# A change to a kernel

A Trainium2 kernel in raw Bass. Each change is traced through the code before it is run; then its result is given, and at the end why.

## The inputs

From the reference program:

~~~python
D_MODEL = 1024
BATCH = 1
SEQ = 256
DEPTH = 2
DEC_BATCH = 8
DEC_SEQ = 8
PAST_LEN = 1024
PAGE_SIZE = 128
N_A_LAYERS = DEPTH // 2
N_B_LAYERS = DEPTH - N_A_LAYERS
H_A = 8
DK_A = D_MODEL // (2 * H_A)
DV_A = D_MODEL // H_A
QK_W = H_A * DK_A
V_W = H_A * DV_A
IN_A_W = 2 * QK_W + 2 * V_W + 2 * H_A
CHUNK = 64
H_B = 8
HD_B = D_MODEL // H_B
QB_W = H_B * HD_B
BLOCK = 256
TOPK = 3
Q_BLOCK = 64
D_FF = 4 * D_MODEL
ALPHA = (2.0 * DEPTH) ** 0.25
BETA = (8.0 * DEPTH) ** -0.25
LN_EPS = 1e-5
F32 = jnp.float32
kernel_name = "yoco_mlstm_moba_decoder_step"
_drawn_inputs = setup_inputs
def setup_inputs(seed: int = 0) -> dict:
    key = jax.random.key(seed)
    ks = jax.random.split(key, 20)
    nrm = jax.random.normal
    n_pages = PAST_LEN // PAGE_SIZE
    n_used = DEC_BATCH * n_pages
    n_pool = (5 * n_used + 3) // 4
    page_table = jax.random.permutation(ks[0], n_pool)[:n_used].reshape(DEC_BATCH, n_pages).astype(jnp.int32)
    x_prompt = nrm(ks[1], (BATCH, SEQ, D_MODEL), F32)
    x_sample = nrm(ks[2], (DEC_BATCH, DEC_SEQ, D_MODEL), F32)
    state_C = 0.5 * nrm(ks[3], (N_A_LAYERS, DEC_BATCH, H_A, DK_A, DV_A), F32)
    state_n = nrm(ks[4], (N_A_LAYERS, DEC_BATCH, H_A, DK_A), F32)
    state_m = nrm(ks[5], (N_A_LAYERS, DEC_BATCH, H_A), F32)
    cache_k = nrm(ks[6], (n_pool, PAGE_SIZE, H_B, HD_B), F32)
    cache_v = nrm(ks[7], (n_pool, PAGE_SIZE, H_B, HD_B), F32)
    in_scale = jnp.concatenate([jnp.ones((2 * QK_W,), F32), jnp.full((V_W,), BETA, F32),
                                jnp.ones((V_W + 2 * H_A,), F32)]) * (D_MODEL ** -0.5)
    w_in_a = nrm(ks[8], (N_A_LAYERS, D_MODEL, IN_A_W), F32) * in_scale
    b_gate_a = jnp.concatenate([0.1 * nrm(ks[9], (N_A_LAYERS, H_A), F32),
                                3.0 + jax.random.uniform(ks[10], (N_A_LAYERS, H_A), F32, 0.0, 3.0)], axis=-1)
    w_out_a = nrm(ks[11], (N_A_LAYERS, V_W, D_MODEL), F32) * (V_W ** -0.5 * BETA)
    w_q_b = nrm(ks[12], (N_B_LAYERS, D_MODEL, QB_W), F32) * (D_MODEL ** -0.5)
    w_out_b = nrm(ks[13], (N_B_LAYERS, QB_W, D_MODEL), F32) * (QB_W ** -0.5 * BETA)
    kv_scale = jnp.concatenate([jnp.ones((QB_W,), F32), jnp.full((QB_W,), BETA, F32)]) * (D_MODEL ** -0.5)
    w_kv = nrm(ks[14], (D_MODEL, 2 * QB_W), F32) * kv_scale
    w_up = nrm(ks[15], (DEPTH, D_MODEL, D_FF), F32) * (D_MODEL ** -0.5)
    w_down = nrm(ks[16], (DEPTH, D_FF, D_MODEL), F32) * (D_FF ** -0.5 * BETA)
    ln_g = 1.0 + 0.02 * nrm(ks[17], (DEPTH, 2, D_MODEL), F32)
    ln_b = 0.02 * nrm(ks[18], (DEPTH, 2, D_MODEL), F32)
    return {"x_prompt": x_prompt, "x_sample": x_sample, "state_C": state_C, "state_n": state_n,
            "state_m": state_m, "cache_k": cache_k, "cache_v": cache_v, "page_table": page_table,
            "w_in_a": w_in_a, "b_gate_a": b_gate_a, "w_out_a": w_out_a, "w_q_b": w_q_b,
            "w_out_b": w_out_b, "w_kv": w_kv, "w_up": w_up, "w_down": w_down,
            "ln_g": ln_g, "ln_b": ln_b}
def setup_inputs(seed=0):
    import zlib
    import numpy as np
    out = dict(_drawn_inputs(seed))
    spreads = {}
    factors = {}
    for name, (base, spread) in spreads.items():
        noise = np.random.default_rng([zlib.crc32(name.encode()), seed]).standard_normal(out[name].shape)
        drawn = base * np.exp(spread * noise) if base else spread * noise
        out[name] = jnp.asarray(drawn.astype(out[name].dtype))
    for name, factor in factors.items():
        out[name] = (out[name] * factor).astype(out[name].dtype)
    return out
~~~

## The kernel

This version passes the check below. Parts that the changes do not touch are left out, as marked.

~~~python
import numpy as np
import concourse.bass as bass
from concourse import mybir
from contextlib import ExitStack
F32 = mybir.dt.float32
F32R = mybir.dt.float32r
I32 = mybir.dt.int32
ALU = mybir.AluOpType
ACT = mybir.ActivationFunctionType
AX = mybir.AxisListType
DM = 1024
NC8 = DM // 128
TP, TS = 256, 64
T = TP + TS
RING = 12
NB, LS = 8, 8
H = 8
DK = 64
PAGES = 8
PG = 128
NPG = NB * PAGES
BIG = 1.0e30
ALPHA = 4.0 ** 0.25
EPS = 1e-5
QSCALE = 128.0 ** -0.5
Q_QK, Q_V, Q_O, Q_WOA, Q_MLP0, Q_WK, Q_WV, Q_WQ, Q_WOB, Q_MLP1, N_QUADS = 0, 1, 2, 3, 4, 12, 13, 14, 15, 16, 24
SIDE_BY_SIDE = (Q_MLP0, Q_WK, Q_MLP1)
UPS = [Q_MLP0 + 2 * g for g in range(4)] + [Q_MLP1 + 2 * g for g in range(4)]
ACT_QUADS = sorted([Q_QK, Q_V, Q_O, Q_WK, Q_WV, Q_WQ] + UPS)
NT = 8 * N_QUADS
RAW, SPL = 4, 4
SLOPES = [2.0 ** -(h + 1) for h in range(H)]
def constants():
    p = np.arange(128)
    ident = np.eye(128, dtype=np.float32)
    ones = np.ones((128, 128), np.float32)
    m = np.full((128, 448), 0.0, np.float32)
    t = np.arange(256)
    m[:, 0:256] = np.where(p[:, None] <= t[None, :], 0, BIG)
    m[:, 256:384] = np.where(p[:, None] <= p[None, :], 0, BIG)
    s = np.arange(64)
    m[0:64, 384:448] = np.where((s[:, None] // 8 == s[None, :] // 8) & (s[:, None] <= s[None, :]), 0, BIG)
    start = np.zeros(T, bool)
    start[0] = True
    start[TP::LS] = True
    rows = np.zeros((128, 2 * T), np.float32)
    rows[:, 0:T] = np.where(start, 0, 1)
    rows[:, T:] = np.where(start, -BIG, 0)
    sel = np.zeros((128, 12 * 128), np.float32)
    for h in range(H):
        sel[h, h * 128:(h + 1) * 128] = 1
        sel[h, (8 + h // 2) * 128 + 64 * (h % 2):(8 + h // 2) * 128 + 64 * (h % 2) + 64] = 1
    d = np.zeros((128, 384), np.float32)
    d[:, 0:128] = np.where(p[None, :] <= p[:, None], p[None, :] - p[:, None], -BIG)
    d[:, 128:384] = np.where(t[None, :] <= 128 + p[:, None], t[None, :] - 128 - p[:, None], -BIG)
    sl = np.array(SLOPES)
    key = np.tile(np.arange(PAGES * PG) - PAGES * PG, (128, 1)).astype(np.float32)
    j, rb, rq = p // 32, p % 32 // 8, p % 8
    sb, sk = s // 8, s % 8
    slope = sl[4 * np.arange(2)[None, :] + j[:, None]]
    g4 = 4 * np.arange(2)
    ok = (sb[None, None, :] == rb[:, None, None] + g4[None, :, None]) & (sk[None, None, :] <= rq[:, None, None])
    bo = np.where(ok[:, :, None, :], slope[:, None, :, None] * sk[None, None, None, :], -BIG)
    bo = bo.reshape(128, 256).astype(np.float32)
    n = np.tile(np.arange(4) + 1.0, (128, 2)).astype(np.float32)
    bm = np.zeros((128, 8), np.float32)
    bm[0:64] = (sb[:, None] == np.arange(NB)[None, :])
    bm4 = np.zeros((128, 4), np.float32)
    bm4[0:64] = (sb[:, None] % 4 == np.arange(4)[None, :])
    base = np.concatenate([ident, ones, bm, bm4], 1)
    return {"c_base": base, "c_mlstm": np.concatenate([m, rows], 1), "c_sel": sel[0:8].copy(),
            "c_attn": np.concatenate([d, key, bo, slope.astype(np.float32), n], 1)}
def bcast(ap, axis, n):
    v = ap.unsqueeze(axis)
    shape = list(v.shape)
    shape[axis] = n
    return v.to_broadcast(shape)
class Own:
    def __init__(self, eng, sem):
        self.eng, self.sem, self.n, self.shift = eng, sem, 0, 0
    def __call__(self, ins):
        self.n += 1
        ins.then_inc(self.sem, 1)
        self.eng.wait_ge(self.sem, self.shift + self.n)
def evac(t):
    q = t // 8
    mine = q in ACT_QUADS
    before = sum(1 for x in range(q) if (x in ACT_QUADS) == mine)
    return (0 if mine else 1), 8 * before + t % 8 + 1
def build(nc, x_prompt, x_sample, state_C, state_n, state_m, cache_k, cache_v, page_table,
          w_in_a, b_gate_a, w_out_a, w_q_b, w_out_b, w_kv, w_up, w_down, ln_g, ln_b,
          c_base, c_mlstm, c_sel, c_attn,
          y_prompt, y_sample, p_C, p_n, p_m, p_k, p_v, s_C, s_n, s_m, s_k_d, s_v_d):
    ctx = ExitStack()
    with ctx:
        at = [nc.sbuf_base + (-nc.sbuf_base) % 64]
        top = nc.sbuf_usable_end
        def put(name, shape, dt=F32, where=at):
            size = 4 * int(np.prod(shape[1:]))
            t = nc.alloc_sbuf_tensor_at(name, shape, dt, offset=where[0])
            where[0] += size + (-size) % 32
            assert where[0] <= top, (name, where[0], top)
            return t
        raw2_at = at[0] + 2 * 8192
        raw = [put(f"raw{i}", [128, 8, 256]) for i in range(RAW)]
        WH = [put(f"w_hi{i}", [128, 8, 128], F32R) for i in range(SPL)]
        WL = [put(f"w_lo{i}", [128, 8, 128], F32R) for i in range(SPL)]
        X = put("x", [128, NC8, T])
        xh_at = at[0]
        XH = put("x_hi", [128, NC8, T], F32R)
        XL = put("x_lo", [128, NC8, T], F32R)
        qk_at = [at[0]]
        hh_at = at[0]
        HH = put("h_hi", [128, NC8, T], F32R)
        HL = put("h_lo", [128, NC8, T], F32R)
        QA = put("q_attn", [128, H, T], F32, qk_at)
        KA = put("k_attn", [128, H, T], F32, qk_at)
        VT = put("v_tok", [128, 3, DM])
        FR = [put(f"fm{i}", [128, T]) for i in range(2)]
        fs_at = at[0]
        FS = [put(f"sq{i}", [128, T]) for i in range(2)]
        A1 = put("sum_x", [128, T])
        A2 = put("sum_xx", [128, T])
        SQ = put("xx", [128, T])
        base = put("base", [128, 268])
        ident, ones, bmask = base[:, 0:128], base[:, 128:256], base[:, 256:264]
        bmask4 = base[:, 264:268]
        lnT = put("ln_cols", [128, 64])
        bg = put("b_gate", [40, 1])
        table = put("page_table", [1, NB * PAGES], I32)
        phase_const = [at[0]]
        cat = put("attn_tables", [128, 384 + 1024 + 256 + 2 + 8])
        dist, keys, bias_own = cat[:, 0:384], cat[:, 384:1408], cat[:, 1408:1664]
        slope, nidx = cat[:, 1664:1666], cat[:, 1666:1674]
        cml = put("mlstm_tables", [128, 448 + 2 * T], F32, phase_const)
        n0 = put("n0", [8, H * DK], F32, phase_const)
        assert phase_const[0] <= at[0]
        phase = at[0]
        a = [phase]
        C0 = put("C", [128, 4, NB, 128], F32, a)
        ewk = [a[0]]
        E = [put(f"decay{i}", [128, 448], F32, a) for i in range(2)]
        W = [put(f"weight{i}", [128, 448], F32, a) for i in range(2)]
        wsK = put("wsk", [128, 3, 512], F32, a)
        wgraw = put("wg_raw", [128, 8, 16], F32, ewk)
        WGH = put("wg_hi", [128, 8, 128], F32R, ewk)
        WGL = put("wg_lo", [128, 8, 128], F32R, ewk)
        lnN = put("ln_rows", [64, 128], F32, ewk)
        assert ewk[0] <= a[0]
        wk2 = [a[0] - 6144 - 7168]
        Wst = put("c_prompt", [128, 512], F32, wk2)
        kT = put("k_mlstm", [128, 4, T], F32, a)
        npr_at = [a[0]]
        npr = put("n_prompt", [1, 512], F32, npr_at)
        qT = put("q_mlstm", [128, 4, T], F32, a)
        sel = put("sel", [8, 12 * 128], F32, a)
        vm_at, az_at, cq_at = [xh_at], [hh_at], [fs_at]
        Vm = put("v_masked", [64, H, 4, 128], F32, vm_at)
        aqZ = put("aq_padded", [128, 4, NB, 32], F32, az_at)
        CQ = put("state_times_q", [128, 4, 128], F32, cq_at)
        aqT = put("aq", [128, 4, TS], F32, a)
        an = put("aqn", [128, 4, TS], F32, a)
        eo = [put(f"exp_o{i}", [128, T], F32, a) for i in range(2)]
        emS = put("exp_neg_m", [128, T], F32, a)
        rec = put("rec", [128, T], F32, a)
        hg = put("h_gated", [128, T], F32, a)
        R = [put(f"row{i}", [8, T], F32, a) for i in range(6)]
        cols = put("cols", [128, 64], F32, a)
        small = put("small", [8, 64], F32, a)
        m0 = small[:, 0:8]
        ael = small[:, 8:16]
        mnew = small[:, 16:25]
        atr = put("a_rows", [8, TS], F32, a)
        aeP = put("ae_pairs", [128, 4, NB], F32, a)
        nout = put("n_out", [8, 512], F32, a)
        b_ = [phase]
        KT = [put(f"k_turned{i}", [128, H, 256], F32, b_) for i in range(2)]
        pt_at = [phase]
        PT = [put(f"probs_turned{i}", [128, 16, 128], F32, pt_at) for i in range(2)]
        vreg = b_[0]
        raw_at, xhl_at = [raw2_at], [xh_at]
        page = [put(f"page{i}", [128, DM], F32, w_) for i, w_ in enumerate([b_] * 4 + [raw_at] * 4 + [xhl_at] * 4)]
        ln_at = [vreg]
        mu = put("ln_mu", [128, T], F32, ln_at)
        var = put("ln_var", [128, T], F32, ln_at)
        rs = put("ln_rstd", [128, T], F32, ln_at)
        tmp = put("ln_tmp", [128, T], F32, ln_at)
        assert ln_at[0] <= b_[0]
        pr, on_at = [b_[0]], [b_[0]]
        L = [put(f"logits{i}", [128, 2, PAGES * PG], F32, b_) for i in range(2)]
        PL = [put(f"p_logit{i}", [128, 384], F32, pr) for i in range(2)]
        PTt = [put(f"p_turned{i}", [128, 384], F32, pr) for i in range(2)]
        pst = put("p_stats", [128, 8 * 8], F32, pr)
        ON = []
        for i in range(2):
            on_at[0] = b_[0] - 8192 * (2 - i)
            ON.append(put(f"o_rows{i}", [128, 4, 2, 128], F32, on_at))
        ko_at, yo_at = [b_[0] - 8192], [b_[0] - 16384]
        YO = [put(f"y_out{i}", [128, 3, 256], F32, yo_at) for i in range(4)]
        KO = [put(f"turned{i}", [128, 3, 128], F32, ko_at) for i in range(2)]
        free_at = [fs_at]
        PTo = [put("own_turned1", [64, 2, 128], F32, free_at)]
        free_at = [fs_at + 4 * T]
        QZ = [put("q_padded0", [128, H, 4, 32], F32, b_), put("q_padded1", [128, H, 4, 32], F32, free_at)]
        PTo.insert(0, put("own_turned0", [64, 2, 128], F32, b_))
        PO = put("own_probs", [128, 2, 2, 64], F32, b_)
        sm = put("soft_small", [128, 2, 56], F32, b_)
        AT = put("attn_prompt", [128, H, TP], F32, b_)
        AO = put("attn_sample", [128, H, TS], F32, b_)
        ps = [ctx.enter_context(nc.psum_tensor(f"ps{i}", [128, 512], F32)) for i in range(8)]
        def sem(name):
            return ctx.enter_context(nc.semaphore(name))
        s_raw = [sem(f"raw_loaded{i}") for i in range(RAW)]
        s_hi, s_lo, s_mm = sem("w_hi_split"), sem("w_lo_split"), sem("tile_done")
        s_ev = [sem("act_emptied"), sem("dve_emptied")]
        s_x, s_base, s_ml, s_gw, s_ln, s_n0, s_c0, s_at, s_tab = [
            sem(n) for n in ("x_in", "base_in", "mlstm_in", "gate_w_in", "ln_in", "n0_in", "c0_in", "attn_in", "table_in")]
        s_m0 = sem("m0_in")
        s_xt, s_xh, s_xl, s_xf = sem("x_turned"), sem("x_hi_done"), sem("x_lo_done"), sem("x_copied")
        s_lnt, s_lnc = sem("ln_turned"), sem("ln_copied")
        s_d, s_a, s_p = sem("dve_own"), sem("act_own"), sem("pool_own")
        s_gz, s_gh, s_gl, s_gp = sem("gate_zeroed"), sem("gate_hi"), sem("gate_lo"), sem("gate_done")
        s_gabs, s_gln, s_mt, s_emn, s_wsl, s_ws, s_al, s_aex = [
            sem(n) for n in ("gate_abs", "gate_log", "m_rows", "emn_rows", "ws_log", "ws_rows", "a_log", "a_rows_done")]
        s_colp, s_col = sem("cols_turned"), sem("cols_copied")
        s_bcp, s_bc = sem("pairs_cast"), sem("pairs_used")
        s_vt, s_vc = sem("v_turned"), sem("v_copied")
        s_sp, s_D, s_E, s_W = sem("mS_done"), sem("decay_log"), sem("decay_exp"), sem("weights_done")
        s_emp, s_emc, s_num, s_hg, s_hh, s_hl = [
            sem(n) for n in ("emn_cast", "emn_copied", "num_done", "gated", "h_hi_done", "h_lo_done")]
        s_kt, s_wk, s_km, s_cp, s_cadd, s_np, s_nadd = [
            sem(n) for n in ("k_tokens", "wsk_done", "wsk_masked_done", "c_product", "c_added", "n_product", "n_added")]
        s_den, s_abs, s_pd = sem("den_done"), sem("abs_den"), sem("divisor_done")
        s_yt, s_yA, s_yD, s_ys, s_yp = [
            sem(n) for n in ("y_turned", "y_copied_act", "y_copied_dve", "y_sample_out", "y_prompt_out")]
        s_vm, s_aqz, s_cq, s_cqc = [
            sem(n) for n in ("v_masked_done", "aq_padded_done", "cq_cast", "cq_copied")]
        s_sq = sem("relu_squared")
        s_sq7, s_pc = sem("last_square"), sem("pool_centred")
        s_st, s_lnp, s_var, s_rs, s_t, s_F, s_al2 = [
            sem(n) for n in ("sums_done", "stats_cast", "var_done", "rstd_guess", "centred", "ln_out", "x_scaled")]
        s_tp, s_tc, s_tv = sem("turn_done"), sem("turn_copied"), sem("v_turn_copied")
# ... lines 243 to 257 left out
        SCORE_BANK = (4, 7, 5, 6)
        TURN_BANK = (2, 3, 0, 2)
        def dense_bank(t):
            if t % 8 == 4 and t // 8 in (Q_MLP0, Q_MLP1):
                return ps[5]
            return ps[9 - t % 8] if t % 8 in (2, 3) and t // 8 in SIDE_BY_SIDE else ps[t % 2]
        def c_bank(j, half):
            return ps[6 - 2 * (j % 2) + half]
        def soft(G):
            return sm[:, G, 0:8], sm[:, G, 8:10], sm[:, G, 10:20]
        def page_banks(P):
            return (2, 3) if P >= 6 and P % 2 else (0, 1)
        block = ctx.enter_context(nc.Block())
        def lhs_k(w):
            return w.rearrange("(k p) n -> p k n", p=128)
        win = w_in_a[0]
        def wsrc(u):
            q, j = u // 4, u % 4
            c = 256 * j
            w, c0 = {Q_QK: (win, 0), Q_V: (win, 1024), Q_O: (win, 2048), Q_WOA: (w_out_a[0], 0),
                     Q_WK: (w_kv, 0), Q_WV: (w_kv, 1024), Q_WQ: (w_q_b[0], 0), Q_WOB: (w_out_b[0], 0)}[q]
            return lhs_k(w[:, c0 + c:c0 + c + 256])
        def y_copy(m, odd, eng, copy, done):
            n = 2 * m + odd
            eng.wait_ge(s_yt, n + 1)
            c = slice(128 * odd, 128 * odd + 128)
            copy(YO[m][:, 0:2, c], ps[4 + n % 4][:, 0:256].rearrange("p (t c) -> p t c", t=2))
            copy(YO[m][0:64, 2, c], ps[4 + n % 4][0:64, 256:384]).then_inc(done, 1)
        @block.sync
        def _(sp):
            def load_unit(u, src, more=0):
                if isinstance(more, int) and u < RAW:
                    pass
                else:
                    sp.wait_ge(s_lo, 2 * (u - RAW) + 2 + 2 * more)
                sp.dma_start(raw[u % RAW][:, :, :], src).then_inc(s_raw[u % RAW], 16)
# ... lines 294 to 316 left out
            def mlp_loads(first, m):
                with sp.Fori(0, 4) as g:
                    for j in range(4):
                        load_unit(4 * first + j, lhs_k(w_up[m][:, bass.ds(g * 1024 + 256 * j, 256)]), 8 * g)
                    for j in range(4):
                        load_unit(4 * first + 4 + j,
                                  lhs_k(w_down[m][bass.ds(g * 1024, 1024), 256 * j:256 * j + 256]), 8 * g)
# ... lines 324 to 329 left out
            def load_page(cache, g, slot, index):
                number = sp.value_load(table[0:1, bass.ds(index, 1)] if not isinstance(index, int)
                                       else table[0:1, index:index + 1], min_val=0, max_val=cache_k.shape[0] - 1)
                if not isinstance(g, int) or g >= RING:
                    sp.wait_ge(s_used, g - RING + 1)
                sp.dma_start(page[slot][:, :], cache[bass.ds(number, 1)].rearrange("a t h d -> (a t) (h d)"))\
                    .then_inc(s_in[slot], 16)
# ... lines 337 to 372 left out
        def _(pe):
# ... lines 374 to 403 left out
            def turn3(bank, src):
                nc.tensor.transpose(bank[:, 0:128], src[:, 0:128], ident)
                nc.tensor.transpose(bank[:, 128:256], src[:, 128:256], ident)
                return nc.tensor.transpose(bank[0:64, 256:384], src[:, 256:320], ident)
# ... lines 408 to 472 left out
            for h in range(H):
                j, r = h // 2, slice(64 * (h % 2), 64 * (h % 2) + 64)
                hs = sel[:, 128 * h:128 * h + 128]
                S, MB, EM, DEN, NUM = ps[2], ps[3], ps[4], ps[5], ps[6 + h % 2]
# ... lines 477 to 494 left out
                def weighted(dst, v0, v1, v2):
                    mm(dst[:, 0:256], v0, w[:, 0:256], start=True, stop=True)
                    mm(dst[:, 128:256], v1, w[:, 256:384], start=False, stop=True, skip_group_check=True)
                    mm(dst[:, 256:320], v2, w[:, 384:448], start=False, stop=True, skip_group_check=True)
# ... lines 499 to 508 left out
            def state_step(n):
# ... lines 510 to 515 left out
                if n == 2:
# ... lines 517 to 523 left out
                    for q in range(2):
                        mm(ps[4][0:1, :], ones[:, 0:1], wsK[:, q, :], start=(q == 0), stop=(q == 1))
                    mm(ps[5][0:8, :], bmask[0:64, :], wsK[0:64, 2, :], start=True, stop=True).then_inc(s_np, 1)
                if 3 <= n < 7:
                    j = n - 3
# ... lines 529 to 558 left out
                def down(g):
                    for n in range(8):
                        dense(dn0 + n, HH, HL, (lambda k: (s_hl, hl0 + k + 1 + 8 * g)) if n == 0 else None, g, 8 * g)
# ... lines 562 to 592 left out
            def p_scores(h):
                if h >= 1:
                    pe.wait_ge(s_pmx, h)
                pe.wait_ge(s_ev[0], evac(8 * Q_WQ + h)[1])
                mm(ps[2][:, 0:128], QA[:, h, 0:128], KA[:, h, 0:128], start=True, stop=True)
                mm(ps[2][:, 128:384], QA[:, h, 128:256], KA[:, h, 0:256], start=True, stop=True).then_inc(s_pS, 1)
            def p_turn(h):
                pe.wait_ge(s_pnm, 2 * h + 2)
                if h >= 1:
                    pe.wait_ge(s_pTc, h)
                pl = PL[h % 2]
                nc.tensor.transpose(ps[3][:, 0:128], pl[:, 0:128], ident)
                nc.tensor.transpose(ps[3][:, 128:256], pl[:, 128:256], ident)
                nc.tensor.transpose(ps[3][:, 256:384], pl[:, 256:384], ident).then_inc(s_pT, 1)
            def p_out(h):
                pe.wait_ge(s_pTc, h + 1)
                pe.wait_ge(s_tv, 8)
                if h >= 1:
                    pe.wait_ge(s_pA, h)
                c = slice(128 * h, 128 * h + 128)
                mm(ps[6][:, 0:256], VT[:, 0, c], PTt[h % 2][:, 0:256], start=True, stop=True)
                mm(ps[6][:, 128:256], VT[:, 1, c], PTt[h % 2][:, 256:384], start=False, stop=True,
                   skip_group_check=True).then_inc(s_pV, 1)
            def p_step(i):
                if 0 <= i - 2 < H:
                    p_out(i - 2)
                if 0 <= i - 1 < H:
                    p_turn(i - 1)
                if 0 <= i < H:
                    p_scores(i)
# ... lines 623 to 684 left out
            def o_bank(G, bb):
                return ps[4 + 2 * G + bb // 2]
# ... lines 687 to 709 left out
            def out_turn(G):
                pe.wait_ge(s_on, G + 1)
                for bb in range(4):
                    for a_ in range(2):
                        c = 256 * (bb % 2) + 128 * a_
                        last = nc.tensor.transpose(o_bank(G, bb)[:, c:c + 128], ON[G][:, bb, a_, :], ident)
                last.then_inc(s_ot, 1)
# ... lines 717 to 751 left out
        def _(act):
            A = nc.scalar.activation
            own = Own(act, s_a)
            def split(t, turn=0):
                u = t // 2
                if t % 2 == 0:
                    act.wait_ge(s_raw[u % RAW], 16 * (u // RAW + 1) + 32 * turn)
                if t >= SPL:
                    act.wait_ge(s_mm, t - SPL + 1 + 16 * turn)
                A(WH[t % SPL][:, :, :], raw[u % RAW][:, :, 128 * (t % 2):128 * (t % 2) + 128], ACT.Copy)\
                    .then_inc(s_hi, 1)
            def tile(t, turn=0):
                act.wait_ge(s_mm, t + 1 + 16 * turn)
                return dense_bank(t)[:, 0:T]
            act.wait_ge(s_gw, 16)
            act.wait_ge(s_gz, 1)
            A(WGH[:, :, 0:8], wgraw[:, :, 0:8], ACT.Copy)
            A(WGH[:, :, 32:40], wgraw[:, :, 8:16], ACT.Copy).then_inc(s_gh, 1)
            for n in range(8):
                act.wait_ge(s_xf, n + 1)
                A(XH[:, n, :], X[:, n, :], ACT.Copy).then_inc(s_xh, 1)
                if n in (3, 5):
                    split((n - 3) // 2)
            split(2)
            split(3)
            def rows_log():
                act.wait_ge(s_gabs, 1)
                own(A(R[2][:, :], R[2][:, :], ACT.Exp, scale=-1.0))
                A(R[2][:, :], R[2][:, :], ACT.Ln, bias=1.0).then_inc(s_gln, 1)
            def rows_exp():
                act.wait_ge(s_mt, 1)
                A(R[1][:, :], R[1][:, :], ACT.Exp, scale=-1.0).then_inc(s_emn, 1)
                act.wait_ge(s_wsl, 1)
                A(R[5][:, :], R[5][:, :], ACT.Exp).then_inc(s_ws, 1)
                act.wait_ge(s_al, 2)
                A(atr[:, :], atr[:, :], ACT.Exp).then_inc(s_aex, 1)
                A(ael, ael, ACT.Exp).then_inc(s_aex, 1)
            for n in range(8):
                t = 8 * Q_QK + n
                if n == 0:
                    rows_log()
                if n == 2:
                    rows_exp()
                if n < 4:
                    A(qT[:, n, :], tile(t), ACT.Copy).then_inc(s_ev[0], 1)
                else:
                    A(kT[:, n - 4, :], tile(t), ACT.Copy, scale=DK ** -0.5).then_inc(s_ev[0], 1)
                split(t + 4)
            for n in range(8):
                t = 8 * Q_V + n
                if n == 7:
                    act.wait_ge(s_cq, 1)
                    A(CQ[0:64, :, :], ps[2][0:64, :].rearrange("p (j v) -> p j v", j=4), ACT.Copy).then_inc(s_cqc, 1)
                    A(CQ[64:128, :, :], ps[6][64:128, :].rearrange("p (j v) -> p j v", j=4), ACT.Copy)\
                        .then_inc(s_cqc, 1)
                o = tile(t)
                if n >= 2:
                    act.wait_ge(s_vt, n - 1)
                A(FR[n % 2][:, :], o, ACT.Copy).then_inc(s_ev[0], 1)
                split(t + 4)
            def h_rounded(h):
                act.wait_ge(s_hg, h + 1)
                A(HH[:, h, :], hg[:, :], ACT.Copy).then_inc(s_hh, 1)
            def abs_den(h):
                act.wait_ge(s_den, h + 1)
                if h >= 2:
                    act.wait_ge(s_hg, h - 1)
                A((A1, A2)[h % 2][:, :], ps[5][:, 0:T], ACT.Abs).then_inc(s_abs, 1)
            for h in range(H):
                t = 8 * Q_O + h
                if h >= 1:
                    abs_den(h - 1)
                act.wait_ge(s_D, h + 1)
                e = E[h % 2]
                A(e[:, 0:256], e[:, 0:256], ACT.Exp, bias=cols[:, h:h + 1], scale=-1.0)
                A(e[:, 256:384], e[:, 256:384], ACT.Exp, bias=cols[:, 8 + h:9 + h], scale=-1.0)
                A(e[0:64, 384:448], e[0:64, 384:448], ACT.Exp, bias=cols[0:64, 16 + h:17 + h], scale=-1.0)\
                    .then_inc(s_E, 1)
                o = tile(t)
                if h >= 2:
                    act.wait_ge(s_pd, h - 1)
                A(eo[h % 2][:, :], o, ACT.Exp, scale=-1.0).then_inc(s_ev[0], 1)
                act.wait_ge(s_emp, h + 1)
                if h >= 1:
                    act.wait_ge(s_pd, h)
                A(emS[:, :], ps[4][:, 0:T], ACT.Copy).then_inc(s_emc, 1)
                if h >= 1:
                    h_rounded(h - 1)
                split(t + 4)
            abs_den(H - 1)
            h_rounded(H - 1)
            outs = [0]
            def store(dst, src):
                act.dma_start(dst, src, allow_slow_non_contiguous=True).then_inc(s_out, 16)
                outs[0] += 1
            for n in range(8):
                t = 8 * Q_WOA + n
                split(t + 4)
                if n == 2:
                    act.wait_ge(s_np, 1)
                    A(npr[:, :], ps[4][0:1, :], ACT.Copy)
                    A(Wst[:, :], ps[3][:, :], ACT.Copy).then_inc(s_nadd, 1)
                    act.wait_ge(s_nadd, 2)
                    for h2 in range(2):
                        act.dma_start(p_C[0, 0].rearrange("(j t) k v -> t k j v", t=2)[h2],
                                      Wst[64 * h2:64 * h2 + 64, :].rearrange("p (j v) -> p j v", j=4)).then_inc(s_po, 16)
                    act.dma_start(p_n[0, 0].rearrange("h k -> (h k)").unsqueeze(0), npr[:, :]).then_inc(s_po, 16)
                    act.dma_start(s_n[0].rearrange("b h k -> b (h k)"), nout[:, :]).then_inc(s_po, 16)
                if n == 1:
                    act.wait_ge(s_nm, 1)
                    store(p_m[0, 0:1, :].rearrange("a h -> h a"), mnew[:, 0:1])
                    store(s_m[0].rearrange("b h -> h b"), mnew[:, 1:9])
            def ln(l, last=False):
                q = (Q_WOA, Q_WK - 1, Q_WOB, N_QUADS - 1)[l]
                act.wait_ge(s_ev[1], evac(8 * q + 7)[1])
                A(FS[0][:, :], X[:, 7, :], ACT.Square).then_inc(s_sq7, 1)
                act.wait_ge(s_var, l + 1)
                own(A(rs[:, :], var[:, :], ACT.Ln))
                A(rs[:, :], rs[:, :], ACT.Exp, scale=-0.5).then_inc(s_rs, 1)
                if not last:
                    for n in range(2):
                        act.wait_ge(s_t, 5 * l + n + 1)
                        A(XH[:, n, :], X[:, n, :], ACT.Copy).then_inc(s_xh, 1)
                for m in range(0 if last else 1, 4):
                    n = 2 * m + 1
                    act.wait_ge(s_t, 5 * l + m + 2 - last)
                    ins = A(X[:, n, :], X[:, n, :], ACT.Identity, bias=lnT[:, 32 + 8 * l + n:33 + 8 * l + n],
                            scale=lnT[:, 8 * l + n:8 * l + n + 1])
                    if last:
                        ins.then_inc(s_F, 1)
                    else:
                        own(ins)
                        A(XH[:, n - 1:n + 1, :], X[:, n - 1:n + 1, :], ACT.Copy).then_inc(s_xh, 2)
            def mlp(q0):
                with act.Fori(0, 4) as g:
                    mlp_round(8 * q0, q0, g, 8)
            def mlp_last(q0):
                with act.Fori(0, 3) as g:
                    mlp_round(8 * q0, q0, g, 8)
                mlp_round(8 * q0, q0, 3, 4)
            def mlp_round(up0, q0, g, splits):
                sq0 = 8 * UPS.index(q0)
                for n in range(8):
                    t = up0 + n
                    o = tile(t, g)
                    if n >= 2:
                        act.wait_ge(s_sq, (sq0 + n - 1) + 8 * g)
                    A(FR[n % 2][:, :], o, ACT.Relu).then_inc(s_ev[0], 1)
                    split(t + 4, g)
                    act.wait_ge(s_sq, sq0 + n + 1 + 8 * g)
                    A(HH[:, n, :], FS[n % 2][:, :], ACT.Copy).then_inc(s_hh, 1)
                for n in range(splits):
                    split(up0 + 8 + n + 4, g)
            ln(0)
            for j in range(4):
                act.wait_ge(s_cadd, 2 * j + 2)
                for h2 in range(2):
                    act.dma_start(s_C[0, :, 2 * j + h2].rearrange("b k v -> k b v"),
                                  C0[64 * h2:64 * h2 + 64, j, :, :]).then_inc(s_co, 16)
            mlp(Q_MLP0)
            ln(1)
            act.wait_ge(s_po, 16 * 4)
            act.wait_ge(s_out, 16 * outs[0])
            def kv_out(i):
                act.wait_ge(s_tp, i + 1)
                if i >= 2:
                    act.wait_ge(s_to[i % 2], 32 * (i // 2))
                A(KO[i % 2][:, 0:2, :], ps[4 + i % 2][:, 0:256].rearrange("p (t c) -> p t c", t=2), ACT.Copy)
                A(KO[i % 2][0:64, 2, :], ps[4 + i % 2][0:64, 256:384], ACT.Copy).then_inc(s_tc, 1)
                act.wait_ge(s_tc, i + 1)
                act.dma_start(p_k[0, :, i, :].rearrange("(t p) d -> p t d", p=128), KO[i % 2][:, 0:2, :])\
                    .then_inc(s_to[i % 2], 16)
                act.dma_start(s_k_rows[:, i, :], KO[i % 2][0:64, 2, :]).then_inc(s_to[i % 2], 16)
            s_k_rows = s_k_d.rearrange("b t h d -> (b t) h d")
            for n in range(8):
                t = 8 * Q_WK + n
                A(KA[:, n, :], tile(t), ACT.Copy).then_inc(s_ev[0], 1)
                split(t + 4)
                if n >= 1:
                    kv_out(n - 1)
            for n in range(8):
                t = 8 * Q_WV + n
                o = tile(t)
                if n >= 2:
                    act.wait_ge(s_tp, 8 + n - 1)
                A(FR[n % 2][:, :], o, ACT.Copy).then_inc(s_ev[0], 1)
                split(t + 4)
                if n == 0:
                    kv_out(7)
            def p_exp(h):
                act.wait_ge(s_pmx, h + 1)
                pl, st = PL[h % 2], pst[:, 8 * h:8 * h + 8]
                A(pl[:, 0:128], pl[:, 0:128], ACT.Exp, bias=st[:, 0:1], accum_out=st[:, 2:3])
                A(pl[:, 128:384], pl[:, 128:384], ACT.Exp, bias=st[:, 1:2], accum_out=st[:, 3:4]).then_inc(s_pex, 1)
            def p_copy(h):
                act.wait_ge(s_pT, h + 1)
                if h >= 2:
                    act.wait_ge(s_pV, h - 1)
                A(PTt[h % 2][:, :], ps[3][:, 0:384], ACT.Copy).then_inc(s_pTc, 1)
            def p_step(i):
                if 0 <= i - 2 < H:
                    act.wait_ge(s_pV, i - 2 + 1)
                    A(AT[:, i - 2, :], ps[6][:, 0:256], ACT.Copy).then_inc(s_pA, 1)
                if 0 <= i - 1 < H:
                    p_copy(i - 1)
                if 0 <= i < H:
                    p_exp(i)
            for n in range(8):
                t = 8 * Q_WQ + n
                A(QA[:, n, :], tile(t), ACT.Copy, scale=QSCALE).then_inc(s_ev[0], 1)
                split(t + 4)
                p_step(n - 1)
                if n == 3:
                    act.wait_ge(s_tv, 8)
                    store(p_v[0].rearrange("(t p) h d -> p t (h d)", p=128), VT[:, 0:2, :])
                    store(s_v_d.rearrange("b t h d -> (b t) (h d)"), VT[0:64, 2, :])
            def q_lay(G):
                act.wait_ge(s_qzz, G + 1)
                act.wait_ge(s_ev[0], evac(8 * Q_WQ + 7)[1])
                for bb in range(4):
                    ins = A(QZ[G][:, :, bb, 8 * bb:8 * bb + 8],
                            QA[:, :, TP + 32 * G + 8 * bb:TP + 32 * G + 8 * bb + 8], ACT.Copy)
                ins.then_inc(s_qz, 1)
            def k_copy(P):
                act.wait_ge(s_used, P + 1)
                if P >= 4:
                    act.wait_ge(s_sc, P // 2 - 1)
                A(KT[P // 2 % 2][:, 0:4, 128 * (P % 2):128 * (P % 2) + 128],
                  ps[page_banks(P)[0]][:, :].rearrange("p (h t) -> p h t", h=4), ACT.Copy).then_inc(s_kA, 1)
            def exp_step(G, i):
# ... lines 982 to 984 left out
                if i < 2:
                    A(PO[:, G, i, :], PO[:, G, i, :], ACT.Exp, bias=nbo[:, i:i + 1],
                      accum_out=acc[:, 5 * i + 4:5 * i + 5]).then_inc(s_ex, 1)
                else:
                    m = i - 2
                    a_, n = m // 4, m % 4
                    c = L[G][:, a_, 256 * n:256 * n + 256]
                    A(c, c, ACT.Exp, bias=nb[:, m:m + 1], accum_out=acc[:, 5 * a_ + n:5 * a_ + n + 1])\
                        .then_inc(s_ex, 1)
            def probs_copy(G):
                act.wait_ge(s_ptt, 5 * G + 1)
                A(PTo[G][:, :, :], ps[1][0:64, 0:256].rearrange("p (a r) -> p a r", a=2), ACT.Copy).then_inc(s_ptc, 1)
                for c in range(4):
                    act.wait_ge(s_ptt, 5 * G + c + 2)
                    A(PT[G][:, 4 * c:4 * c + 4, :], ps[TURN_BANK[c]][:, :].rearrange("p (m r) -> p m r", m=4),
                      ACT.Copy).then_inc(s_ptc, 1)
            def out_copy(G):
                act.wait_ge(s_ot, G + 1)
                for bb in range(4):
                    b = 4 * G + bb
                    src = ps[4 + 2 * G + bb // 2][:, 256 * (bb % 2):256 * (bb % 2) + 256]\
                        .rearrange("p (h r) -> p h r", h=8)[:, :, 8 * bb:8 * bb + 8]
                    ins = A(AO[:, :, 8 * b:8 * b + 8], src, ACT.Copy)
                ins.then_inc(s_ao, 1)
# ... lines 1009 to 1049 left out
        def _(dve):
            V = nc.vector
            own = Own(dve, s_d)
            def split(t, turn=0):
                dve.wait_ge(s_hi, t + 1 + 16 * turn)
                V.tensor_tensor(WL[t % SPL][:, :, :], raw[(t // 2) % RAW][:, :, 128 * (t % 2):128 * (t % 2) + 128],
                                WH[t % SPL][:, :, :].bitcast(F32), ALU.subtract).then_inc(s_lo, 1)
# ... lines 1057 to 1059 left out
            def x_rest(n):
                dve.wait_ge(s_xf, n + 1)
                dve.wait_ge(s_xh, n + 1)
                V.tensor_tensor(XL[:, n, :], X[:, n, :], XH[:, n, :].bitcast(F32), ALU.subtract).then_inc(s_xl, 1)
# ... lines 1064 to 1125 left out
            def v_copy(n, done, bank):
                c = slice(128 * n, 128 * n + 128)
                V.tensor_copy(VT[:, 0:2, c], bank[:, 0:256].rearrange("p (t c) -> p t c", t=2))
                V.tensor_copy(VT[0:64, 2, c], bank[0:64, 256:384]).then_inc(done, 1)
# ... lines 1130 to 1136 left out
            def decay(h):
                dve.wait_ge(s_sp, h + 1)
                e = E[h % 2]
                V.tensor_tensor(e[:, 0:256], ps[3][:, 0:256], cml[:, 0:256], ALU.add)
                V.tensor_tensor(e[:, 256:384], ps[3][:, 128:256], cml[:, 256:384], ALU.add)
                V.tensor_tensor(e[0:64, 384:448], ps[3][0:64, 256:320], cml[0:64, 384:448], ALU.add)\
                    .then_inc(s_D, 1)
            def weights(h):
                dve.wait_ge(s_E, h + 1)
                if h >= 2:
                    dve.wait_ge(s_num, h - 1)
                w, e = W[h % 2], E[h % 2]
                V.tensor_tensor(w[:, 0:384], ps[2][:, 0:384], e[:, 0:384], ALU.mult)
                V.tensor_tensor(w[0:64, 384:448], ps[2][0:64, 384:448], e[0:64, 384:448], ALU.mult)\
                    .then_inc(s_W, 1)
            def divisor(h):
                d = (A1, A2)[h % 2][:, :]
                dve.wait_ge(s_abs, h + 1)
                dve.wait_ge(s_emc, h + 1)
                own(V.tensor_tensor(d, d, emS[:, :], ALU.max))
                V.scalar_tensor_tensor(d, eo[h % 2][:, :], 1.0, d, ALU.add, ALU.mult).then_inc(s_pd, 1)
            def gated(h):
                dve.wait_ge(s_pd, h + 1)
                own(V.reciprocal(rec[:, :], (A1, A2)[h % 2][:, :]))
                dve.wait_ge(s_num, h + 1)
                if h >= 1:
                    dve.wait_ge(s_hh, h)
                V.tensor_tensor(hg[:, :], ps[6 + h % 2][:, 0:T], rec[:, :], ALU.mult).then_inc(s_hg, 1)
            def h_rest(h):
                dve.wait_ge(s_hh, h + 1)
                V.tensor_tensor(HL[:, h, :], hg[:, :], HH[:, h, :].bitcast(F32), ALU.subtract).then_inc(s_hl, 1)
# ... lines 1168 to 1179 left out
            h_rest(H - 1)
            def residual(t, turn=0, scale=None):
                n = t % 8
                dve.wait_ge(s_mm, t + 1 + 16 * turn)
                if scale is None:
                    ins = V.tensor_tensor(X[:, n, :], X[:, n, :], ps[t % 2][:, 0:T], ALU.add)
                else:
                    ins = V.scalar_tensor_tensor(X[:, n, :], X[:, n, :], scale, ps[t % 2][:, 0:T], ALU.mult, ALU.add)
                ins.then_inc(s_ev[1], 1)
            def state(n):
# ... lines 1190 to 1221 left out
            def ln(l, last=False):
# ... lines 1223 to 1227 left out
                dve.wait_ge(s_lnp, 2 * l + 2)
                own(V.scalar_tensor_tensor(var[:, :], ps[3][:, 0:T], 1.0 / DM, tmp[:, :], ALU.mult, ALU.subtract))
                V.tensor_scalar(var[:, :], var[:, :], 0.0, EPS, ALU.max, ALU.add).then_inc(s_var, 1)
                for m in range(2):
                    pair = X[:, 2 * m:2 * m + 2, :]
                    own(V.tensor_tensor(pair, pair, bcast(mu[:, :], 1, 2), ALU.subtract))
                dve.wait_ge(s_rs, l + 1)
                own(V.scalar_tensor_tensor(tmp[:, :], rs[:, :], -0.5, var[:, :], ALU.mult, ALU.mult))
                own(V.tensor_tensor(tmp[:, :], tmp[:, :], rs[:, :], ALU.mult))
                own(V.scalar_tensor_tensor(rs[:, :], tmp[:, :], 1.5, rs[:, :], ALU.add, ALU.mult))
                def rest(m):
                    dve.wait_ge(s_xh, (8, 16, 32)[l] + 2 * m + 2)
                    V.tensor_tensor(XL[:, 2 * m:2 * m + 2, :], X[:, 2 * m:2 * m + 2, :],
                                    XH[:, 2 * m:2 * m + 2, :].bitcast(F32), ALU.subtract).then_inc(s_xl, 2)
                def gain(n):
                    return V.tensor_scalar(X[:, n, :], X[:, n, :], lnT[:, 8 * l + n:8 * l + n + 1],
                                           lnT[:, 32 + 8 * l + n:33 + 8 * l + n], ALU.mult, ALU.add)
                if not last:
                    for n in range(2):
                        own(V.tensor_tensor(X[:, n, :], X[:, n, :], rs[:, :], ALU.mult))
                        gain(n).then_inc(s_t, 1)
                    for n in range(2):
# ... lines 1250 to 1252 left out
                for m in range(0 if last else 1, 4):
                    pair = X[:, 2 * m:2 * m + 2, :]
                    if m >= 2:
                        dve.wait_ge(s_pc, 2 * l + m - 1)
                    own(V.tensor_tensor(pair, pair, bcast(rs[:, :], 1, 2), ALU.mult))
                    gain(2 * m).then_inc(s_t, 1)
                    if m >= 2 and not last:
# ... lines 1260 to 1291 left out
            def p_max(h):
                dve.wait_ge(s_pS, h + 1)
                if h >= 2:
                    dve.wait_ge(s_pT, h - 1)
                pl, st = PL[h % 2], pst[:, 8 * h:8 * h + 8]
                own(V.scalar_tensor_tensor(pl[:, :], dist, SLOPES[h], ps[2][:, 0:384], ALU.mult, ALU.add))
                V.tensor_reduce(st[:, 0:1], pl[:, 0:128], AX.X, ALU.max, negate=True)
                V.tensor_reduce(st[:, 1:2], pl[:, 128:384], AX.X, ALU.max, negate=True).then_inc(s_pmx, 1)
            def p_norm(h):
                dve.wait_ge(s_pex, h + 1)
                pl, st = PL[h % 2], pst[:, 8 * h:8 * h + 8]
                own(V.reciprocal(st[:, 4:6], st[:, 2:4]))
                V.tensor_scalar(pl[:, 0:128], pl[:, 0:128], st[:, 4:5], None, ALU.mult).then_inc(s_pnm, 1)
                V.tensor_scalar(pl[:, 128:384], pl[:, 128:384], st[:, 5:6], None, ALU.mult).then_inc(s_pnm, 1)
            def p_step(i):
                if 0 <= i < H:
                    p_max(i)
                if 0 <= i < H:
                    p_norm(i)
# ... lines 1311 to 1317 left out
            def k_copy(P):
                dve.wait_ge(s_used, P + 1)
                if P >= 4:
                    dve.wait_ge(s_sc, P // 2 - 1)
                V.tensor_copy(KT[P // 2 % 2][:, 4:8, 128 * (P % 2):128 * (P % 2) + 128],
                              ps[page_banks(P)[1]][:, :].rearrange("p (h t) -> p h t", h=4)).then_inc(s_kD, 1)
            def parts(G):
                s = sm[:, G, :]
                return s[:, 22:30], s[:, 30:38], s[:, 38:46], s[:, 46:48], s[:, 48:50], s[:, 50:52], s[:, 52:54]
            def logits(G, c):
                bsum = parts(G)[0]
                bank = ps[SCORE_BANK[c]]
                V.tensor_reduce(bsum[:, 2 * c:2 * c + 2], bank[:, :].rearrange("p (n k) -> p n k", n=2),
                                AX.X, ALU.add)
                V.scalar_tensor_tensor(L[G][:, c // 2, 512 * (c % 2):512 * (c % 2) + 512],
                                       keys[:, 512 * (c % 2):512 * (c % 2) + 512], slope[:, c // 2:c // 2 + 1],
                                       bank[:, :], ALU.mult, ALU.add).then_inc(s_Lr, 1)
            def block_max(G):
                _, mxb, _, omx, _, _, _ = parts(G)
                dve.wait_ge(s_Lr, 4 * G + 4)
                V.tensor_reduce(mxb, L[G][:, :, :].rearrange("p a (n k) -> p (a n) k", n=4), AX.X, ALU.max)
                own(V.tensor_reduce(omx, PO[:, G, :, :], AX.X, ALU.max))
            def left_out(G):
                bsum, _, pen, _, mn, ix, _ = parts(G)
                an_ = "p (a n) -> p a n"
                own(V.tensor_reduce(mn, bsum.rearrange(an_, a=2), AX.X, ALU.min))
                own(V.tensor_tensor(pen.rearrange(an_, a=2), bsum.rearrange(an_, a=2), bcast(mn, 2, 4), ALU.is_le))
                own(V.tensor_tensor(pen, pen, nidx, ALU.mult))
                own(V.tensor_reduce(ix, pen.rearrange(an_, a=2), AX.X, ALU.max))
                own(V.tensor_tensor(pen.rearrange(an_, a=2), nidx.rearrange(an_, a=2), bcast(ix, 2, 4), ALU.is_equal))
                own(V.tensor_scalar(pen, pen, -BIG, None, ALU.mult))
            def biases(G):
                _, mxb, pen, omx, _, _, m2 = parts(G)
                nb, nbo, _ = soft(G)
                an_ = "p (a n) -> p a n"
                own(V.tensor_tensor(mxb, mxb, pen, ALU.add))
                own(V.tensor_reduce(m2, mxb.rearrange(an_, a=2), AX.X, ALU.max))
                own(V.tensor_tensor(m2, m2, omx, ALU.max))
                V.tensor_scalar(nbo, m2, -1.0, None, ALU.mult)
                V.tensor_tensor(nb.rearrange(an_, a=2), pen.rearrange(an_, a=2), bcast(m2, 2, 4), ALU.subtract)\
                    .then_inc(s_sm, 1)
            def scale_out(G):
                den, rden = sm[:, G, 20:22], sm[:, G, 54:56]
                dve.wait_ge(s_ex, 10 * G + 10)
                own(V.tensor_reduce(den, soft(G)[2].rearrange("p (a n) -> p a n", a=2), AX.X, ALU.add))
                own(V.reciprocal(rden, den))
                dve.wait_ge(s_used, NPG + 32 * G + 32)
                for c in range(4):
                    bb, a_ = 2 * (c // 2), c % 2
                    ins = V.tensor_scalar(ON[G][:, bb:bb + 2, a_, :],
                                          ps[4 + 2 * G + c // 2][:, :]
                                          .rearrange("p (b a d) -> p b a d", b=2, a=2)[:, :, a_, :],
                                          rden[:, a_:a_ + 1], None, ALU.mult)
                ins.then_inc(s_on, 1)
            dve.wait_ge(s_own, 1)
            V.tensor_tensor(PO[:, :, :, :].rearrange("p g a k -> p (g a k)"), ps[7][:, 0:256], bias_own, ALU.add)\
                .then_inc(s_ownr, 1)
            dve.wait_ge(s_ownr, 1)
            for P in range(NPG):
                k_copy(P)
                if P == 33:
                    dve.wait_ge(s_sc, 16)
                    logits(0, 0)
                    logits(0, 2)
                elif P == 35:
                    logits(0, 1)
                    logits(0, 3)
                elif P == 37:
                    block_max(0)
                elif P == 39:
                    left_out(0)
                    biases(0)
            for i in range(2):
                dve.wait_ge(s_to[i], 32 * 4)
            dve.wait_ge(s_sc, 32)
            for c in (0, 2, 1, 3):
                logits(1, c)
            block_max(1)
            left_out(1)
            biases(1)
            scale_out(0)
            for n in range(8):
                dve.wait_ge(s_xhp, n + 1)
                V.tensor_tensor(XL[:, n, 0:TP], AT[:, n, :], XH[:, n, 0:TP].bitcast(F32), ALU.subtract)
            scale_out(1)
            for n in range(8):
                dve.wait_ge(s_xh, 8 * 3 + n + 1)
                V.tensor_tensor(XL[:, n, TP:T], AO[:, n, :], XH[:, n, TP:T].bitcast(F32), ALU.subtract)\
                    .then_inc(s_xl, 1)
            dve.wait_ge(s_al2, 16)
            for n in range(8):
                split(8 * Q_WOB + n + 3)
                residual(8 * Q_WOB + n)
            ln(2)
            with dve.Fori(0, 3) as g:
                mlp_round(Q_MLP1, g, 8)
            mlp_round(Q_MLP1, 3, 5)
            ln(3, True)
            for m in range(4):
                y_copy(m, 1, dve, V.tensor_copy, s_yD)
        @block.gpsimd
        def _(pool):
            G = nc.gpsimd
            own = Own(pool, s_p)
            def sums(l, q, n):
                pool.wait_ge(s_ev[1], evac(8 * q + n)[1])
                if n == 0:
                    G.tensor_copy(A1[:, :], X[:, 0, :])
                    own(G.tensor_tensor(A2[:, :], X[:, 0, :], X[:, 0, :], ALU.mult))
                else:
                    own(G.tensor_tensor(SQ[:, :], X[:, n, :], X[:, n, :], ALU.mult))
                    G.tensor_tensor(A1[:, :], A1[:, :], X[:, n, :], ALU.add)
                    own(G.tensor_tensor(A2[:, :], A2[:, :], SQ[:, :], ALU.add))
                if n == 6:
                    G.tensor_copy(SQ[:, 0:1], A2[:, 0:1]).then_inc(s_st, 1)
            def centred(l):
                pool.wait_ge(s_var, l + 1)
                for m in range(2, 4):
                    pair = X[:, 2 * m:2 * m + 2, :]
                    G.tensor_tensor(pair, pair, bcast(mu[:, :], 1, 2), ALU.subtract).then_inc(s_pc, 1)
            def scaled(l):
                for m in range(4):
                    pair = X[:, 2 * m:2 * m + 2, :]
                    pool.wait_ge(s_xl, (8, 16, 32)[l] + 2 * m + 2)
                    G.tensor_scalar(pair, pair, ALPHA, 1.0, ALU.mult, ALU.mult).then_inc(s_al2, 2)
            own(G.memset(aqZ[:, :, :, :], 0.0))
            pool.wait_ge(s_bc, 1)
            for b in range(NB):
                ins = G.tensor_copy(aqZ[:, :, b, 8 * (b % 4):8 * (b % 4) + 8], aqT[:, :, 8 * b:8 * b + 8])
            ins.then_inc(s_aqz, 1)
            pool.wait_ge(s_mm, 8 * Q_O + 8)
            pool.wait_ge(s_vc, 8)
            for h in range(H):
                G.tensor_tensor(Vm[:, h, :, :], bcast(VT[0:64, 2, 128 * h:128 * h + 128], 1, 4),
                                bcast(bmask4[0:64, :], 2, 128), ALU.mult).then_inc(s_vm, 1)
            for n in range(7):
                sums(0, Q_WOA, n)
            centred(0)
            scaled(0)
            for n in range(7):
                sums(1, Q_WK - 1, n)
            centred(1)
            scaled(1)
            for group in range(2):
                G.memset(QZ[group][:, :, :, :], 0.0).then_inc(s_qzz, 1)
            for n in range(7):
                sums(2, Q_WOB, n)
            centred(2)
            scaled(2)
            for n in range(7):
                sums(3, N_QUADS - 1, n)
            centred(3)
INS = ["x_prompt", "x_sample", "state_C", "state_n", "state_m", "cache_k", "cache_v", "page_table", "w_in_a",
       "b_gate_a", "w_out_a", "w_q_b", "w_out_b", "w_kv", "w_up", "w_down", "ln_g", "ln_b"]
OUTS = [(1, TP, DM), (NB, LS, DM), (1, 1, H, DK, 128), (1, 1, H, DK), (1, 1, H), (1, TP, H, 128), (1, TP, H, 128),
        (1, NB, H, DK, 128), (1, NB, H, DK), (1, NB, H), (NB, LS, H, 128), (NB, LS, H, 128)]
def kernel(**inputs):
    import concourse.bacc as bacc
    from concourse.bass_utils import run_bass_kernel_spmd
    nc = bacc.Bacc("TRN2", target_bir_lowering=False, num_devices=1)
    named = {n: np.ascontiguousarray(inputs[n]) for n in INS}
    named.update(constants())
    arrays, args = {}, []
    for name, a in named.items():
        arrays[f"in_{name}_dram"] = a
        args.append(nc.dram_tensor(f"in_{name}_dram", a.shape, mybir.dt.from_np(a.dtype), kind="ExternalInput").ap())
    for i, shape in enumerate(OUTS):
        args.append(nc.dram_tensor(f"out_{i}_dram", shape, F32, kind="ExternalOutput").ap())
    build(nc, *args)
    r = run_bass_kernel_spmd(nc, [arrays], core_ids=[0])
    return tuple(r.results[0][f"out_{i}_dram"] for i in range(len(OUTS)))
~~~

## The check

Each version is built for the chip and then run in the instruction-level simulator with its race detector on. The run must end, and the outputs must be finite and agree with the reference within bounds. A version can fail by a data race, a semaphore race, a deadlock, NaN or inf, wrong values, a read of memory that it has not written, or a refusal by the build. The simulator fills memory that was never written with NaN and refuses most reads of bytes that still belong to an earlier tile.

## Change 1, to the kernel above

~~~diff
--- before.py
+++ after.py
@@ -127,6 +127,7 @@
         bmask4 = base[:, 264:268]
         lnT = put("ln_cols", [128, 64])
         bg = put("b_gate", [40, 1])
+        mhalf = put("minus_half", [128, 1])
         table = put("page_table", [1, NB * PAGES], I32)
         phase_const = [at[0]]
         cat = put("attn_tables", [128, 384 + 1024 + 256 + 2 + 8])
@@ -865,9 +866,6 @@
                 q = (Q_WOA, Q_WK - 1, Q_WOB, N_QUADS - 1)[l]
                 act.wait_ge(s_ev[1], evac(8 * q + 7)[1])
                 A(FS[0][:, :], X[:, 7, :], ACT.Square).then_inc(s_sq7, 1)
-                act.wait_ge(s_var, l + 1)
-                own(A(rs[:, :], var[:, :], ACT.Ln))
-                A(rs[:, :], rs[:, :], ACT.Exp, scale=-0.5).then_inc(s_rs, 1)
                 if not last:
                     for n in range(2):
                         act.wait_ge(s_t, 5 * l + n + 1)
@@ -1432,6 +1430,7 @@
                     G.tensor_copy(SQ[:, 0:1], A2[:, 0:1]).then_inc(s_st, 1)
             def centred(l):
                 pool.wait_ge(s_var, l + 1)
+                G.tensor_tensor(rs[:, :], var[:, :], mhalf[:, 0:1].to_broadcast([128, T]), ALU.pow).then_inc(s_rs, 1)
                 for m in range(2, 4):
                     pair = X[:, 2 * m:2 * m + 2, :]
                     G.tensor_tensor(pair, pair, bcast(mu[:, :], 1, 2), ALU.subtract).then_inc(s_pc, 1)
@@ -1440,6 +1439,7 @@
                     pair = X[:, 2 * m:2 * m + 2, :]
                     pool.wait_ge(s_xl, (8, 16, 32)[l] + 2 * m + 2)
                     G.tensor_scalar(pair, pair, ALPHA, 1.0, ALU.mult, ALU.mult).then_inc(s_al2, 2)
+            own(G.memset(mhalf[:, :], -0.5))
             own(G.memset(aqZ[:, :, :, :], 0.0))
             pool.wait_ge(s_bc, 1)
             for b in range(NB):
~~~

### Trace

1. Hunks in order.
   - A: `mhalf = put("minus_half", [128, 1])`, placed between `bg` and `table`, shifts every later address.
   - B: in ACT `ln`, the `s_var` wait, the Ln, the Exp and the `s_rs` increment go. One `own` call goes with them.
   - C: Pool `centred` gains a `tensor_tensor` with `ALU.pow`, reading `var` and `mhalf`, writing `rs` and incrementing `s_rs`.
   - D: Pool gains `own(G.memset(mhalf[:, :], -0.5))` as its first instruction.

2. Space. `mhalf` is 4 bytes, padded to 32. Old sum to `phase`:
   - raw 32768, WH and WL 32768, five 10240 buffers 51200, VT 12288.
   - FR and FS 5120, A1/A2/SQ 3840, base 1088, lnT 256, bg 32, table 256, cat 6720.
   - Total: 146336.

   The `a` branch adds 65152, giving 211488. The `b_` branch adds KT 16384, pages 16384, L 16384, QZ0 4096, PTo0 1024, PO 1024, sm 448, AT 8192 and AO 2048. That is 65984, giving 212320. With 32 more it is 212352, plus the aligned start. The Trainium skill's SBUF page gives about 208 KiB usable, 212992. The start is a multiple of 64, and the old version fits. Then 212352 is still within about 208 KiB, and `where[0] <= top` likely still holds.

3. Does any overlay land on `mhalf`? QA and KA end with HL. CQ (2048 bytes from `fs_at`) and QZ1 (`fs_at` + 1280 to + 5376) end inside the 6400 bytes of FS, A1, A2 and SQ. `phase_const` starts after `table`. YO and ON count down from ends inside the `b_` region. Nothing reaches it. Its writer is the memset, waited for by `own` before the first `centred`.

4. Operand legality. `var`, `rs` and the broadcast `mhalf` are all fp32 SBUF, 128 partitions starting at 0, on GpSimd; no PSUM is involved. `to_broadcast([128, T])` gives a step of 0 over 320, the form that `bcast` already feeds to Pool. The Trainium skill does not say whether GpSimd's elementwise op takes `pow`; this remains a small residual risk.

5. Values. `V.tensor_scalar(var, var, 0.0, EPS, ALU.max, ALU.add)` keeps `var` at 1e-5 or more, so `var ** -0.5` is at most about 316 and finite. DVE then forms `rs * (1.5 - 0.5 * rs * rs * var)`, one Newton step that keeps an exact root and improves a rough one.

6. RAW on `var` and `rs`. DVE increments `s_var` on its last write. Pool waits `s_var >= l + 1`: 1, 2, 3, 4 for the four calls. The pow increments `s_rs` to 1, 2, 3, 4, and DVE waits `s_rs, l + 1` before reading `rs`. Pool is now the only printed incrementer, one per layer, so no two increments can satisfy one wait interchangeably.

7. Could the new writer hit older users of `rs` bytes? `rs` lies at `vreg` + 2560 to + 3840, over E[1] and W[0] and later page0. For l = 0, DVE passed `s_num` 8 in `gated(7)` before `var`, so PE has read W[0]. DVE's own E reads precede that, and ACT's exponentials were waited for by `s_E`. For l = 2, `scale_out(1)` waited `s_used >= NPG + 64`, before DVE wrote `var` in the same page0. Between layers, DVE's reads of old `rs` precede its next `s_var`. Each order carries to Pool through `s_var`.

8. Does `var` get overwritten under Pool's read? DVE passes `s_rs` only after the pow completes, and every later rewrite of `var` follows that on DVE.

9. Waits removed from ACT. Its next wait is `s_t` at 5l + 1, or at 16 for the last layer. Earlier layers give 5 each, so 15 before l = 3, and 16 is the first increment there; each follows `s_var` and `s_rs` on DVE. X[:, 7] is read by ACT's Square and rewritten by Pool after `s_var`. The link `s_sq7` to PE to `s_lnp` is in left-out lines, but this pair is unchanged. `own` on ACT counts consistently, as does Pool's, with one more. No `own` is in the printed ACT `Fori` bodies.

10. Is there a cycle? Pool reaches `centred(l)` after `sums` up to n = 6, needing only `s_ev[1]`. DVE gives `s_var` before waiting for `s_rs`, and its subtractions of pairs 0 and 1 need nothing from the pow. Pool's pair 2 and 3 subtractions come after the pow and touch other bytes. No cycle forms.

11. Weighing: the riskiest new access is Pool's write of `rs` over bytes once W[0] and page0, closed by `pool.wait_ge(s_var, l + 1)`. The remaining doubt is the build's acceptance of `pow` on this engine. The forecast is a pass.

Verdict before the run: it passes the check (chance of passing: 85 in 100).

### Result

The version passed the check.

## Why change 1 passed

A near version produced NaN or inf:

~~~text
NonfiniteError: ln_rstd_137 has 16 nonfinite elements, 0.0390625%
~~~

From that version to this one:

~~~diff
--- before.py
+++ after.py
@@ -128,4 +128,5 @@
         lnT = put("ln_cols", [128, 64])
         bg = put("b_gate", [40, 1])
+        mhalf = put("minus_half", [128, 1])
         table = put("page_table", [1, NB * PAGES], I32)
         phase_const = [at[0]]
@@ -1430,5 +1431,5 @@
             def centred(l):
                 pool.wait_ge(s_var, l + 1)
-                G.tensor_tensor(rs[:, :], var[:, :], bmask[:, 0:1].to_broadcast([128, T]), ALU.pow).then_inc(s_rs, 1)
+                G.tensor_tensor(rs[:, :], var[:, :], mhalf[:, 0:1].to_broadcast([128, T]), ALU.pow).then_inc(s_rs, 1)
                 for m in range(2, 4):
                     pair = X[:, 2 * m:2 * m + 2, :]
@@ -1439,4 +1440,5 @@
                     pool.wait_ge(s_xl, (8, 16, 32)[l] + 2 * m + 2)
                     G.tensor_scalar(pair, pair, ALPHA, 1.0, ALU.mult, ALU.mult).then_inc(s_al2, 2)
+            own(G.memset(mhalf[:, :], -0.5))
             own(G.memset(aqZ[:, :, :, :], 0.0))
             pool.wait_ge(s_bc, 1)
~~~

The change could most easily have broken at the exponent, because Newton's step repairs only a close root. `G.memset(mhalf[:, :], -0.5)`, wrapped in `own`, fills all 128 partitions before any `centred` call. The pow then gives `var ** -0.5`, and `pool.wait_ge(s_var, l + 1)` orders it after the write of `var`. DVE waits for `s_rs` at `l + 1` before it reads `rs`. `var` is at least EPS, so the root is finite.

The near version took the exponent from `bmask[:, 0:1]`. By `constants`, that column is 1 on partitions 0 to 7 and 0 on the rest, so the pow gave `var` itself or 1. DVE's step `rs * (1.5 - 0.5 * rs * rs * var)` then turns `rs = var` into a term in the fourth power of `var`. Nothing pulls it back to the root, and wrong scales carry into later layers.

The message fits. `ln_rstd` holds 128 x 320 = 40960 elements, and 16 of them is 0.0390625%, which is what two tokens on the eight partitions with exponent 1 would give. Overflow there is the likely path; the message names neither the layer nor the elements. The deciding rule, that the exponent must be -0.5 on every partition, comes from the code. Chip behaviour was not run.

The trace in hindsight. The forecast was right. Step 5 decided it, with steps 3 and 6: a floored `var`, an exponent written before use, and a wait on each side of the pow. The byte sums recount to 146336, 65152, 65984 and 212352, and the `s_t` value of 16 for the last layer holds. The result settles two open doubts: the build and simulator accept `ALU.pow` on this engine (step 4), and the space fits (step 2), where the room of about 208 KiB was the skill's rounded figure. Step 9 leaned on left-out lines for the `s_sq7` path, which the change does not touch. Step 5 did not ask what a wrong exponent would do.

To carry over. When a root moves to a pow with a tensor exponent, check the exponent's value on every partition and its write before first use. A following Newton step refines a near root but can amplify a wrong one.
